# A change to a kernel

A Trainium2 kernel in Tile. Each change is traced through the code before it is run; then its result is given, and at the end why.

## The inputs

From the reference program:

~~~python
D_MODEL = 1024
BATCH = 1
SEQ = 1024
DEPTH = 1
CHUNK = 64
EPS = 1e-6
N_MOD = 6
D_HGRN = 512
D_S5 = 256
D_LRU = 256
D_MIX = D_HGRN + D_S5 + D_LRU
HGRN_HEADS = 4
HGRN_DK = D_HGRN // HGRN_HEADS
S5_GROUP = 16
S5_GROUPS = D_S5 // S5_GROUP
S5_STATE = 64
S5_DT_MIN = 0.001
S5_DT_MAX = 0.1
LRU_BLOCKS = 4
LRU_BLOCK = D_LRU // LRU_BLOCKS
CONV_W = 4
LRU_C = 8.0
PEER_HEADS = 8
N_KEYS = 128
N_EXPERTS = N_KEYS * N_KEYS
PEER_DQ = 256
PEER_TOPK = 16
PEER_BLOCK = 128
IN_COLS = 4 * D_HGRN + D_S5 + 2 * D_LRU
IN_SPLITS = (D_HGRN, 2 * D_HGRN, 3 * D_HGRN, 4 * D_HGRN, 4 * D_HGRN + D_S5, 4 * D_HGRN + D_S5 + D_LRU)
kernel_name = 'hybrid_hgrn2_s5_rglru_peer_adaln'
~~~

The reference program's inputs, by name, type and shape:

~~~text
x: float32 [1, 1024, 1024]
c: float32 [1, 1024]
w_mod: float32 [1, 1024, 6144]
b_mod: float32 [1, 6144]
g_mix: float32 [1, 1024]
w_in: float32 [1, 1024, 2816]
hgrn_lb_logits: float32 [1, 512]
s5_a_re: float32 [1, 16, 64]
s5_a_im: float32 [1, 16, 64]
s5_b_re: float32 [1, 16, 64, 16]
s5_b_im: float32 [1, 16, 64, 16]
s5_c_re: float32 [1, 16, 16, 64]
s5_c_im: float32 [1, 16, 16, 64]
s5_log_dt: float32 [1, 16]
s5_d: float32 [1, 256]
s5_w_glu: float32 [1, 256, 256]
s5_b_glu: float32 [1, 256]
lru_conv_w: float32 [1, 4, 256]
lru_conv_b: float32 [1, 256]
lru_w_a: float32 [1, 4, 64, 64]
lru_b_a: float32 [1, 256]
lru_w_x: float32 [1, 4, 64, 64]
lru_b_x: float32 [1, 256]
lru_lambda: float32 [1, 256]
g_branch: float32 [1, 1024]
w_out: float32 [1, 1024, 1024]
g_ffn: float32 [1, 1024]
peer_w_q: float32 [1, 1024, 2048]
peer_sub_keys: float32 [1, 2, 128, 128]
peer_u: float32 [1, 16384, 1024]
peer_v: float32 [1, 16384, 1024]
g_final: float32 [1024]
~~~

## The kernel

This version passes the check below. Parts that the changes do not touch are left out, as marked.

~~~python
from contextlib import ExitStack
from itertools import chain
import math
import concourse.bass as bass
import concourse.tile as tile
from concourse import mybir
from concourse._compat import with_exitstack
from concourse.masks import make_identity
F32 = mybir.dt.float32
I32 = mybir.dt.int32
U32 = mybir.dt.uint32
U8 = mybir.dt.uint8
F32R = mybir.dt.float32r
AF = mybir.ActivationFunctionType
OP = mybir.AluOpType
AX = mybir.AxisListType
SEQ = 1024
DM = 1024
KT = DM // 128
EPS = 1e-6
BLOCKS = [1, 1, 2, 2, 2]
NTILE = SEQ // 128
DSET = [2, 3, 4, 5]
ND = len(DSET) * 128
TBM = 256
GT = 16
GA = 8
AGB = 3
SB = 4
OB = 6
GK = 2
PS = 3
PH = 1
SG = 4
WB = 6
NQ = 4
UB = 3
UHB = 4
UB = 3
RB = 5
EB = 3
V_DVE = [4, 5, 0, 0, 0, 0, 8, 8]
PLAN = [("F", 0), ("P", 0, None), ("F", 1), ("F", 2), ("F", 3), ("F", 4), ("P", 1, 0), ("P", None, 1), ("D",),
        ("P", 6, None), ("P", 7, 6), ("P", None, 7), ("E",)]
NH = 4
HP = 8
TOPK = 16
NS = HP * TOPK
NK = 128
CANDS = [(a, TOPK // (a + 1)) for a in range(TOPK)]
NCAND = sum(n for _, n in CANDS)
NEG = -3.0e38
COL_Q, COL_F, COL_I, COL_G, COL_U, COL_X, COL_Z = 0, 512, 1024, 1536, 2048, 2304, 2560
VECS = [("c", 8), ("b_mod", 48), ("g_mix", 8), ("g_branch", 8), ("g_ffn", 8), ("hgrn_lb_logits", 4),
# ... lines 55 to 57 left out
def trunk(ctx, tc, x, c, w_mod, b_mod, g_mix, w_in, hgrn_lb_logits, s5_a_re, s5_a_im, s5_b_re, s5_b_im,
# ... lines 59 to 62 left out
    V, S, G, P_, D = nc.vector, nc.scalar, nc.gpsimd, nc.tensor, nc.sync
# ... lines 64 to 69 left out
    keep = ctx.enter_context(tc.tile_pool(name="keep", bufs=1))
    pk_ = ctx.enter_context(tc.tile_pool(name="pk", bufs=2))
    rp = ctx.enter_context(tc.tile_pool(name="rp", bufs=RB))
    rctx, fctx = ExitStack(), ExitStack()
    rows_ = [rp]
    sm = rctx.enter_context(tc.tile_pool(name="sm", bufs=2))
    ps = fctx.enter_context(tc.tile_pool(name="ps", bufs=PS, space=bass.MemoryType.PSUM))
    pg_ = fctx.enter_context(tc.tile_pool(name="pg", bufs=GK, space=bass.MemoryType.PSUM))
    ph = fctx.enter_context(tc.tile_pool(name="ph", bufs=PH, space=bass.MemoryType.PSUM))
    pa = fctx.enter_context(tc.tile_pool(name="pa", bufs=1, space=bass.MemoryType.PSUM))
    const = fctx.enter_context(tc.tile_pool(name="const", bufs=1))
    wp = fctx.enter_context(tc.tile_pool(name="wp", bufs=3))
    hp_ = fctx.enter_context(tc.tile_pool(name="hp", bufs=2))
    pp = fctx.enter_context(tc.tile_pool(name="pp", bufs=1))
    t2 = fctx.enter_context(tc.tile_pool(name="t2", bufs=2))
    gp = fctx.enter_context(tc.tile_pool(name="gp", bufs=1))
    sfp = fctx.enter_context(tc.tile_pool(name="sf", bufs=2))
    def bank():
        return ps.tile([128, 512], F32, name="bank")
    def T4():
        return t2.tile([128, 1024], F32, name="s5", bufs=SB)
    def T2():
        return t2.tile([128, 512], F32, name="t2")
    def TS():
        return T4()[:, 0:512]
    def tile_n(pool, name, shape, n, **kw):
        return pool.tile([128] + shape[:-1] + [TBM], F32, name=name, **kw)[(slice(None),) * len(shape) + (slice(0, n),)]
    def mm(o, l, r, st, sp):
        P_.matmul(o, l, r, start=st, stop=sp)
    ident = keep.tile([128, 128], F32, name="ident")
    make_identity(nc, ident)
    ones = const.tile([128, 128], F32, name="ones")
    V.memset(ones, 1.0)
    epsc = keep.tile([128, 1], F32, name="epsc")
    V.memset(epsc, EPS)
    iof = keep.tile([128, 128], F32, name="iof")
    G.iota(iof, [[1, 128]], base=0, channel_multiplier=0, allow_small_or_imprecise_dtypes=True)
    rows = TS()[:, 0:128]
    V.memset(rows, 0.0)
    col = {}
    r0 = 0
    for nm, n in VECS:
# ... lines 112 to 114 left out
        elif nm in ("s5_a_re", "s5_a_im"):
            ap = ap[0].rearrange("(k two) s -> k (two s)", two=2)
        else:
            ap = ap.rearrange("o (k p) -> (o k) p", p=128)
        S.dma_start(out=rows[r0:r0 + n], in_=ap)
        col[nm] = r0
        r0 += n
    cols = const.tile([128, 128], F32, name="cols")
    b0 = bank()
    P_.transpose(b0[:, 0:128], rows, ident)
    V.tensor_copy(cols, b0[:, 0:128])
    def cv(nm, i=0, n=None):
        a = col[nm] + i
        return cols[:, a:a + (1 if n is None else n)]
    cond = const.tile([128, KT], F32, name="cond")
    S.activation(cond, cv("c", 0, 8), AF.Silu)
    mod = const.tile([128, 48], F32, name="mod")
    def load_w(w, c0):
        t = wp.tile([128, KT, 128], F32, name="w")
        D.dma_start(out=t, in_=w[:, c0:c0 + 128].rearrange("(k p) n -> p k n", p=128))
        return t
    def load_w2(w, k0, c0):
        t = wp.tile([128, 2, 512], F32, name="w")
        D.dma_start(out=t, in_=w[k0 * 128:(k0 + 2) * 128, c0:c0 + 512].rearrange("(k p) n -> p k n", p=128))
        return t
    def mod_rows(a):
        pm = bank()
        for k0 in range(0, KT, 2):
            w = load_w2(w_mod, k0, a * 128)
            for k in range(2):
                mm(pm, cond[:, k0 + k:k0 + k + 1].to_broadcast([128, 128]), w[:, k], k0 + k == 0, k0 + k == KT - 1)
        return pm
    def mod_cols(a):
        pm = mod_rows(a)
        for i in range(4):
            jk = TS()[:, 0:128]
            V.scalar_tensor_tensor(jk, pm[:, i * 128:i * 128 + 128], 1.0, ident, op0=OP.mult, op1=OP.mult,
                                   accum_out=mod[:, a + i:a + i + 1])
        V.tensor_tensor(mod[:, a:a + 4], mod[:, a:a + 4], cv("b_mod", a, 4), OP.add)
    for a in (0, 4, 8, 12):
        mod_cols(a)
    gmod = const.tile([128, KT], F32, name="gmod")
    V.scalar_tensor_tensor(gmod, mod[:, 8:16], 1.0, cv("g_mix", 0, 8), op0=OP.add, op1=OP.mult)
    def load_x(t):
        xt = T4()
        D.dma_start(out=xt, in_=x[t * 128:(t + 1) * 128])
        return xt
    def rstd_rows(ss, n, p=""):
        sm_ = pk_ if p else sfp
        r = sm_.tile([128, 1], F32, name=p + "rs")
        S.activation(r, ss, AF.Sqrt, bias=epsc, scale=1.0 / n)
        r2 = sm_.tile([128, 1], F32, name=p + "rs2")
        V.reciprocal(r2, r)
        return r2
    def rstd_newton(ss, n):
        nw = pk_.tile([128, 3], F32, name="nw")
        a, y, t = [nw[:, i:i + 1] for i in range(3)]
        V.tensor_scalar(a, ss, 1.0 / n, EPS, op0=OP.mult, op1=OP.add)
        V.tensor_single_scalar(t.bitcast(I32), a.bitcast(I32), 1, OP.arith_shift_right)
        V.tensor_scalar(y.bitcast(I32), t.bitcast(I32), -1.0, float(0x5F3759DF), op0=OP.mult, op1=OP.add)
        for _ in range(4):
            V.scalar_tensor_tensor(t, y, a, y, op0=OP.mult, op1=OP.mult)
            V.tensor_scalar(t, t, -0.5, 1.5, op0=OP.mult, op1=OP.add)
            V.tensor_tensor(y, y, t, OP.mult)
        return y
    def sumsq(xt, scr, p=""):
        ss = (pk_ if p else sfp).tile([128, 1], F32, name=p + "ss")
        S.activation(scr, xt, AF.Square, accum_out=ss)
        return ss
    it_ = TS()[:, 0:128].bitcast(I32)
    G.iota(it_, [[1, 128]], base=0, channel_multiplier=0)
    is_ = TS()[:, 0:128].bitcast(I32)
    G.iota(is_, [[0, 128]], base=0, channel_multiplier=1)
# ... lines 188 to 194 left out
    V.scalar_tensor_tensor(xm, xf, 1.0, sf, op0=OP.add, op1=OP.mult)
    masks = const.tile([128, 8, 128], U8, name="masks")
# ... lines 197 to 202 left out
    lbt = const.tile([128, 4, 4], F32, name="lbt")
# ... lines 204 to 208 left out
    lb = const.tile([128, 4], F32, name="lb")
    V.tensor_tensor(lb, lbt[:, 3], lbt[:, 3], OP.subtract)
    lb1 = const.tile([128, 4], F32, name="lb1")
    V.tensor_scalar(lb1, lb, -1.0, 1.0, op0=OP.mult, op1=OP.add)
    bd = const.tile([128, 4, 128], F32, name="bd")
# ... lines 214 to 218 left out
    sp = const.tile([128, 8, 2], F32, name="sp")
# ... lines 220 to 233 left out
    spp = const.tile([128, 2], F32, name="spp")
    spn = const.tile([128, 2], F32, name="spn")
    V.tensor_scalar(spp, sp[:, 7], 8.0, None, op0=OP.mult)
    V.tensor_scalar(spn, sp[:, 7], -8.0, None, op0=OP.mult)
    CW = [6.28125, 0.0019350051879882812, 3.0199159819567e-07]
    MAGIC = 12582912.0
    PI = 3.1415925
    def reduce_angle(a, n, tmp):
        V.tensor_scalar(tmp, a, 1.0 / (2.0 * math.pi), MAGIC, op0=OP.mult, op1=OP.add)
        V.tensor_scalar(tmp, tmp, MAGIC, None, op0=OP.subtract)
        for k in CW:
            V.scalar_tensor_tensor(a, tmp, -k, a, op0=OP.mult, op1=OP.add)
        V.tensor_scalar(a, a, PI, -PI, op0=OP.min, op1=OP.max)
    halfpi = const.tile([128, 1], F32, name="halfpi")
    V.memset(halfpi, math.pi / 2)
    def sincos(s_out, c_out, a, tmp):
        S.activation(s_out, a, AF.Sin)
        S.activation(tmp, a, AF.Abs)
        S.activation(c_out, tmp, AF.Sin, bias=halfpi, scale=-1.0)
    ld = const.tile([8, 2], F32, name="ld")
    S.dma_start(out=ld, in_=s5_log_dt.rearrange("o (k two) -> (o k) two", two=2))
# ... lines 255 to 258 left out
    z5 = const.tile([128, 16, 8], F32, name="z5")
# ... lines 260 to 274 left out
    V.tensor_scalar(nr, abr, 1.0, None, op0=OP.subtract)
# ... lines 276 to 286 left out
        S.dma_start(out=t, in_=a[0].rearrange("(k two) s c -> (two s) k c", two=2))
    bT = const.tile([128, 2, 8, 128], F32, name="bT")
# ... lines 289 to 307 left out
    cT = const.tile([128, 3, 2, 128], F32, name="cT")
# ... lines 309 to 320 left out
    dec = const.tile([128, 8, 128], F32, name="dec")
# ... lines 322 to 324 left out
    G.iota(tau, [[1, 128]], base=1, channel_multiplier=0, allow_small_or_imprecise_dtypes=True)
    rotc = const.tile([128, 8, 128], F32, name="rotc")
    rots = const.tile([128, 8, 128], F32, name="rots")
    for half in range(2):
# ... lines 329 to 335 left out
    wglu = const.tile([128, 2, 256], F32, name="wglu")
    S.dma_start(out=wglu, in_=s5_w_glu[0].rearrange("(k p) n -> p k n", p=128))
    skT = const.tile([128, 2, 128], F32, name="skT")
    sk = TS()[:, 0:256].rearrange("p (a d) -> p a d", a=2)
    S.dma_start(out=sk, in_=peer_sub_keys[0].rearrange("a k d -> k a d"))
# ... lines 341 to 344 left out
    io50 = sm.tile([128, NCAND], F32, name="io50")
    G.iota(io50, [[1, NCAND]], base=0, channel_multiplier=0, allow_small_or_imprecise_dtypes=True)
    state = const.tile([128, NH, 128], F32, name="state")
    V.memset(state, 0.0)
    s5s = const.tile([128, 2, 8], F32, name="s5s")
    V.memset(s5s, 0.0)
    xc_tail = const.tile([128, 2, 3], F32, name="xc_tail")
    V.memset(xc_tail, 0.0)
    lru_h = const.tile([128, 2], F32, name="lru_h")
    V.memset(lru_h, 0.0)
    bcast = {}
    x1d = tc.dram_tile([SEQ, DM], F32, name="x1d")
    h2r = tc.dram_tile([SEQ, DM], F32, name="h2r")
    h2d = tc.dram_tile([128, KT, ND], F32, name="h2d")
    gd = tc.dram_tile([ND // GT, 128, NK, GT], F32, name="gd")
    gff = const.tile([128, KT], F32, name="gff")
    def bc_row(nm, a):
        t = (keep if nm == "gt2" else const).tile([128, DM], F32, name=nm)
        for half in range(2):
            hs = slice(half * 512, half * 512 + 512)
            c0 = a * 128 + half * 512
            br = T2()
            D.dma_start(out=br, in_=b_mod[:, c0:c0 + 512].to_broadcast([128, 512]))
            V.tensor_tensor(t[:, hs], mod_rows(a + 4 * half), br, OP.add)
        bcast[nm] = t
    def late_mod():
        bc_row("gt1", 16)
        for a in (24, 28, 32, 36):
            mod_cols(a)
        V.scalar_tensor_tensor(gff, mod[:, 32:40], 1.0, cv("g_ffn", 0, 8), op0=OP.add, op1=OP.mult)
    def branch_norm(y, ks, n):
        TB = y[0].shape[-1]
        sq = [None] * len(ks)
        pb = bank()
        for i, k in enumerate(ks):
            s_ = TS()[:, 0:TB]
            S.activation(s_, y[k], AF.Square)
            mm(pb[:, 0:TB], ones, s_, i == 0, i == len(ks) - 1)
        r = TS()[:, 0:TB]
        S.activation(r, pb[:, 0:TB], AF.Sqrt, bias=epsc, scale=1.0 / n)
        V.reciprocal(r, r)
        for k in ks:
            V.scalar_tensor_tensor(y[k], y[k], cv("g_branch", k), r, op0=OP.mult, op1=OP.mult)
    def norm_T(xt, hT, j, sc_, sh_):
        xn = T4()
        r = rstd_rows(sumsq(xt, xn), DM)
        S.activation(xn, xt, AF.Copy, scale=r)
        for half in range(2):
            bk = bank()
            for k in range(4):
                kk = 4 * half + k
                P_.transpose(bk[:, k * 128:k * 128 + 128], xn[:, kk * 128:kk * 128 + 128], ident)
            for k in range(4):
                kk = 4 * half + k
                S.activation(hT[:, kk, j * 128:j * 128 + 128], bk[:, k * 128:k * 128 + 128], AF.Identity,
                             bias=sh_[:, kk:kk + 1], scale=sc_[:, kk:kk + 1])
    def front(t0, NT):
        TB = 128 * NT
        hT = tile_n(hp_, "hT", [KT, TB], TB)
        for j in range(NT):
            norm_T(load_x(t0 + j), hT, j, gmod, mod[:, 0:8])
        def proj(c0):
            w = load_w(w_in, c0)
            bk = bank()
            for k in range(KT):
                mm(bk[:, 0:TB], w[:, k], hT[:, k], k == 0, k == KT - 1)
            return bk[:, 0:TB]
        f = tile_n(pp, "f", [NH, TB], TB)
        q = tile_n(pp, "q", [NH, TB], TB)
        kk_ = tile_n(pp, "kk_", [NH, TB], TB)
        v = pp.tile([128, TBM // 128, 512], F32, name="v")
        u = tile_n(pp, "u", [2, TB], TB)
        xc = pp.tile([128, 2, TBM + 3], F32, name="xc")[:, :, 0:TB + 3]
# ... lines 418 to 420 left out
        for h in range(NH):
            S.activation(f[:, h], f[:, h], AF.Identity, bias=lb[:, h:h + 1], scale=lb1[:, h:h + 1])
        S.activation(kk_, f, AF.Identity, bias=ones[:, 0:1], scale=-1.0)
        for h in range(NH):
            S.activation(q[:, h], proj(COL_Q + 128 * h), AF.Silu)
        vb = [bank() for _ in range(NT)]
        for k0 in range(0, KT, 2):
            w = load_w2(w_in, k0, COL_I)
            for j in range(NT):
                for k in range(2):
                    mm(vb[j], hT[:, k0 + k, j * 128:j * 128 + 128], w[:, k], k0 + k == 0, k0 + k == KT - 1)
        for j in range(NT):
            S.copy(v[:, j], vb[j])
        V.tensor_copy(xc[:, :, 0:3], xc_tail)
# ... lines 435 to 441 left out
        E_ = G if t0 > 0 else V
        def s5_parts():
            ys = tile_n(t2, "ys", [2, TB], TB, bufs=1)
            for cc in range(NT):
                cs_ = slice(cc * 128, cc * 128 + 128)
                for qg in range(2):
                    yield
                    kq = slice(4 * qg, 4 * qg + 4)
                    w = T4().rearrange("p (r k t) -> p r k t", r=2, k=4)
                    x_ = T4().rearrange("p (r k t) -> p r k t", r=2, k=4)
                    pb = [bank().rearrange("p (k t) -> p k t", k=4) for _ in range(2)]
                    for j in range(4):
                        for ri in range(2):
                            mm(pb[ri][:, j], bT[:, ri, 4 * qg + j], u[:, qg, cs_], True, True)
                    rc = rotc[:, kq].unsqueeze(1).to_broadcast([128, 2, 4, 128])
                    rs = rots[:, kq].unsqueeze(1).to_broadcast([128, 2, 4, 128])
# ... lines 458 to 479 left out
                    V.scalar_tensor_tensor(ys[:, qg, cs_], u[:, qg, cs_], cv("s5_d", qg), py[:, 0:128],
                                           op0=OP.mult, op1=OP.add)
            yield
            S.activation(ys, ys, AF.Gelu_apprx_tanh)
            for qo in range(2):
                pg = bank()
                for qi in range(2):
                    mm(pg[:, 0:TB], wglu[:, qi, qo * 128:qo * 128 + 128], ys[:, qi], qi == 0, qi == 1)
                S.activation(u[:, qo], pg[:, 0:TB], AF.Sigmoid, bias=cv("s5_b_glu", qo))
            V.tensor_tensor(u, u, ys, OP.mult)
        def lru_parts():
# ... lines 491 to 494 left out
            for i in range(2):
                V.tensor_scalar(xv[:, i], xc[:, i, 0:TB], cv("lru_conv_w", i), cv("lru_conv_b", i),
                                op0=OP.mult, op1=OP.add)
                for w in range(1, 4):
                    V.scalar_tensor_tensor(xv[:, i], xc[:, i, w:w + TB], cv("lru_conv_w", 2 * w + i), xv[:, i],
                                           op0=OP.mult, op1=OP.add)
            yield
            for i in range(2):
                pg = bank()
                mm(pg[:, 0:TB], bd[:, i], xv[:, i], True, True)
                mm(pg[:, TB:2 * TB], bd[:, 2 + i], xv[:, i], True, True)
                S.activation(ga[:, i], pg[:, 0:TB], AF.Sigmoid, bias=cv("lru_b_a", i))
                S.activation(gi[:, i], pg[:, TB:2 * TB], AF.Sigmoid, bias=cv("lru_b_x", i))
            for i in range(2):
                S.activation(aw[:, i], ga[:, i], AF.Tanh, scale=spp[:, i:i + 1])
                S.activation(ga[:, i], ga[:, i], AF.Exp, scale=spn[:, i:i + 1])
            yield
            V.tensor_tensor(gi, gi, xv, OP.mult)
            S.activation(xv, ga, AF.Square)
# ... lines 514 to 519 left out
            V.tensor_tensor(zg, xv, zg, OP.mult)
            yield
        yh = f
        cks = [slice(cc * 128, cc * 128 + 128) for cc in range(NT)]
        scT = []
        for cc in range(NT):
            sc_ = t2.tile([128, NH, 128], F32, name="scT", bufs=2)
            G.memset(sc_, 0.0)
            scT.append(sc_)
        def level(m):
            for cc in range(NT):
                pk = ph.tile([128, NH, 128], F32, name="pk")
                for h in range(NH):
                    mm(pk[:, h], kk_[:, h, cks[cc]], q[:, h, cks[cc]], True, True)
                V.copy_predicated(scT[cc], masks[:, m].unsqueeze(1).to_broadcast([128, NH, 128]), pk)
        parts = chain(lru_parts(), s5_parts())
        level(0)
        next(parts, None)
        V.tensor_tensor(q, q, f, OP.mult)
        pr = f
        for m in range(7):
            level(m + 1)
            next(parts, None)
            bs = 1 << m
            n = TB // (2 * bs)
            qv = q.rearrange("p h (n e b) -> p h n e b", e=2, b=bs)[:, :, :, 1]
            kv = kk_.rearrange("p h (n e b) -> p h n e b", e=2, b=bs)[:, :, :, 0]
            prv = pr.rearrange("p h (n e) -> p h n e", e=2)
            prn = sfp.tile([128, NH, TBM // (2 * bs)], F32, name=f"pr{m}", bufs=1)[:, :, 0:n]
            if bs == 1:
                qv, kv = qv[:, :, :, 0], kv[:, :, :, 0]
                V.tensor_tensor(qv, qv, prv[:, :, :, 0], OP.mult)
                V.tensor_tensor(kv, kv, prv[:, :, :, 1], OP.mult)
            else:
                V.tensor_tensor(qv, qv, prv[:, :, :, 0].unsqueeze(3).to_broadcast([128, NH, n, bs]), OP.mult)
                V.tensor_tensor(kv, kv, prv[:, :, :, 1].unsqueeze(3).to_broadcast([128, NH, n, bs]), OP.mult)
            V.tensor_tensor(prn, prv[:, :, :, 0], prv[:, :, :, 1], OP.mult)
            pr = prn
        for cc in range(NT):
            cs_ = cks[cc]
            po = bank()
            for h in range(NH):
                hs = slice(h * 128, h * 128 + 128)
                mm(po[:, hs], v[:, cc, hs], scT[cc][:, h], True, False)
                mm(po[:, hs], state[:, h], q[:, h, cs_], False, True)
            pt = bank()
            for h in range(NH):
                P_.transpose(pt[:, h * 128:h * 128 + 128], kk_[:, h, cs_], ident)
            kt = T2()
            S.copy(kt, pt)
            pst = bank()
            for h in range(NH):
                hs = slice(h * 128, h * 128 + 128)
                mm(pst[:, hs], kt[:, hs], v[:, cc, hs], True, True)
            for h in range(NH):
                V.scalar_tensor_tensor(state[:, h], state[:, h], pr[:, h, cc:cc + 1], pst[:, h * 128:h * 128 + 128],
# ... lines 576 to 579 left out
            S.copy(o_, po)
            pn = bank()
            mm(pn, ones, sq, True, True)
            rn = T2()
            S.activation(rn, pn, AF.Sqrt, bias=epsc, scale=1.0 / 128)
            V.reciprocal(rn, rn)
            V.tensor_tensor(yh[:, :, cs_], o_.rearrange("p (h t) -> p h t", h=NH),
                            rn.rearrange("p (h t) -> p h t", h=NH), OP.mult)
        for _ in parts:
            pass
        g = tile_n(pp, "q", [NH, TB], TB)
        for h in range(NH):
            S.activation(g[:, h], proj(COL_G + 128 * h), AF.Silu)
        V.tensor_tensor(yh, yh, g, OP.mult)
        y = [yh[:, h] for h in range(NH)] + [u[:, i] for i in range(2)] + [zg[:, i] for i in range(2)]
        if t0 == 0:
            late_mod()
        branch_norm(y, [0, 1, 2, 3], 512)
        branch_norm(y, [4, 5], 256)
        branch_norm(y, [6, 7], 256)
        xts = [load_x(t0 + j) for j in range(NT)]
        for half in range(2):
            po = [bank() for _ in range(NT)]
            for k0 in range(0, KT, 2):
                w = load_w2(w_out, k0, half * 512)
                for j in range(NT):
                    for k in range(2):
                        mm(po[j], y[k0 + k][:, j * 128:j * 128 + 128], w[:, k], k0 + k == 0, k0 + k == KT - 1)
            hs = slice(half * 512, half * 512 + 512)
            for j in range(NT):
                t = T2()
                V.tensor_tensor(t, po[j], bcast["gt1"][:, hs], OP.mult)
                V.tensor_tensor(xts[j][:, hs], xts[j][:, hs], t, OP.add)
        h2s = []
        h2T = tile_n(hp_, "hT", [KT, TB], TB)
        for j in range(NT):
            D.dma_start(out=x1d[(t0 + j) * 128:(t0 + j + 1) * 128], in_=xts[j])
            norm_T(xts[j], h2T, j, gff, mod[:, 24:32])
            if t0 + j in DSET:
                tk = DSET.index(t0 + j) * 128
                D.dma_start(out=h2d[:, :, tk:tk + 128], in_=h2T[:, :, j * 128:j * 128 + 128])
                h2s.append(None)
                continue
            h2 = T4()
            for half in range(2):
                bk = bank()
                for k in range(4):
                    kk = 4 * half + k
                    P_.transpose(bk[:, k * 128:k * 128 + 128], h2T[:, kk, j * 128:j * 128 + 128], ident)
                S.copy(h2[:, half * 512:half * 512 + 512], bk)
            D.dma_start(out=h2r[(t0 + j) * 128:(t0 + j + 1) * 128], in_=h2)
            h2s.append(None)
        vals = [sm.tile([128, 16, TOPK], F32, name="vals", bufs=2) for _ in range(NT)]
        inds = [sm.tile([128, 16, TOPK], U32, name="inds", bufs=2) for _ in range(NT)]
        for hpi in range(2 * HP):
            w = load_w(w_q, hpi * 128)
            bk = bank()
            for k in range(KT):
                mm(bk[:, 0:TB], w[:, k], h2T[:, k], k == 0, k == KT - 1)
            qT = t2.tile([128, TBM], F32, name="qT", bufs=2)[:, 0:TB]
            S.copy(qT, bk[:, 0:TB])
            bs = bank()
            for j in range(NT):
                mm(bs[:, j * 128:j * 128 + 128], qT[:, j * 128:j * 128 + 128], skT[:, hpi % 2], True, True)
            sc = t2.tile([128, TBM], F32, name="sc", bufs=2)[:, 0:TB]
            S.copy(sc, bs[:, 0:TB])
            for j in range(NT):
                sj = sc[:, j * 128:j * 128 + 128]
                top16(vals[j][:, hpi], inds[j][:, hpi], sj, 128)
        res = []
        for j in range(NT):
            res.append(route(vals[j], inds[j], E_, t0 + j in DSET))
            if t0 + j in DSET:
                gates(DSET.index(t0 + j), res[-1][0])
        return h2s, res
    def top16(vo, io, s_, n):
        rest = sm.tile([128, n], F32, name=f"rest{n}")
        V.max(vo[:, 0:8], s_)
        V.max_index(io[:, 0:8], vo[:, 0:8], s_)
        V.match_replace(rest, vo[:, 0:8], s_, NEG)
        V.max(vo[:, 8:16], rest)
        V.max_index(io[:, 8:16], vo[:, 8:16], rest)
    def route(vals, inds, E_, dense):
        vv = vals.rearrange("p (h e) k -> p h e k", e=2)
        fi = sm.tile([128, 16, TOPK], F32, name="fi", bufs=1)
        V.tensor_copy(fi, inds)
        fv = fi.rearrange("p (h e) k -> p h e k", e=2)
        V.tensor_scalar(fv[:, :, 0], fv[:, :, 0], float(NK), None, op0=OP.mult)
        cand = sm.tile([128, HP, NCAND], F32, name="cand", bufs=1)
        cidx = sm.tile([128, HP, NCAND], F32, name="cidx", bufs=1)
        o = 0
        for a, n in CANDS:
            if n > 1:
                for dst, s_ in ((cand, vv), (cidx, fv)):
                    V.tensor_tensor(dst[:, :, o:o + n], s_[:, :, 1, 0:n],
                                    s_[:, :, 0, a:a + 1].to_broadcast([128, HP, n]), OP.add)
                o += n
        m = NCAND - o
        for dst, s_ in ((cand, vv), (cidx, fv)):
            V.tensor_tensor(dst[:, :, o:], s_[:, :, 0, TOPK - m:], s_[:, :, 1, 0:1].to_broadcast([128, HP, m]), OP.add)
        best = sm.tile([128, HP, TOPK], F32, name="best", bufs=1)
        pos = sm.tile([128, HP, TOPK], U32, name="pos", bufs=1)
        for h in range(HP):
            top16(best[:, h], pos[:, h], cand[:, h], NCAND)
        pf = sm.tile([128, HP, TOPK], F32, name="pf", bufs=1)
        V.tensor_copy(pf, pos)
        ef = sm.tile([128, HP, TOPK], F32, name="ef", bufs=1)
        for h in range(HP):
            oh = sm.tile([128, TOPK, NCAND], F32, name="oh", bufs=1)
            V.tensor_tensor(oh, io50.unsqueeze(1).to_broadcast([128, TOPK, NCAND]),
                            pf[:, h].unsqueeze(2).to_broadcast([128, TOPK, NCAND]), OP.is_equal)
            E_.tensor_tensor(oh, oh, cidx[:, h].unsqueeze(1).to_broadcast([128, TOPK, NCAND]), OP.mult)
            V.tensor_reduce(ef[:, h], oh, AX.X, OP.add)
        eid = (sm if dense else pk_).tile([128, HP * TOPK], I32, name="pos" if dense else "eid", bufs=1 if dense else EB)
        V.tensor_copy(eid, ef.rearrange("p h k -> p (h k)"))
        gate = (sm if dense else pk_).tile([128, HP, TOPK], F32, name="pf" if dense else "gate", bufs=1 if dense else EB)
        V.tensor_tensor(gate, best, best[:, :, 0:1].to_broadcast([128, HP, TOPK]), OP.subtract)
        S.activation(gate, gate, AF.Exp)
        if dense:
            ti = sm.tile([128, 2, NS], I32, name="fi", bufs=1)
        gs = sm.tile([128, HP], F32, name="gs")
        V.tensor_reduce(gs, gate, AX.X, OP.add)
        V.reciprocal(gs, gs)
        V.tensor_tensor(gate, gate, gs.unsqueeze(2).to_broadcast([128, HP, TOPK]), OP.mult)
        if not dense:
            return eid, gate
        V.tensor_single_scalar(ti[:, 0], eid, 7, OP.arith_shift_right)
        V.tensor_single_scalar(ti[:, 1], eid, 127, OP.bitwise_and)
        tf = sm.tile([128, HP, NCAND], F32, name="cand", bufs=1).rearrange("p h n -> p (h n)")[:, 0:2 * NS]
        tf = tf.rearrange("p (a s) -> p a s", a=2)
        V.tensor_copy(tf, ti)
        bk = pg_.tile([128, 4, 128], F32, name="gk")
        P_.transpose(bk[:, 0], tf[:, 0], ident)
        P_.transpose(bk[:, 1], tf[:, 1], ident)
        P_.transpose(bk[:, 2], gate.rearrange("p h k -> p (h k)"), ident)
        tT = gp.tile([128, 3, NS], F32, name="tT", bufs=len(DSET))
        S.copy(tT, bk[:, 0:3])
        S.activation(tT[:, 1], bk[:, 1], AF.Copy, scale=-1.0)
        return tT, None
    class Tok:
        pass
    def u_start(t, h2, eid, gate):
        o = Tok()
        o.t, o.h2, o.eid, o.gate = t, h2, eid, gate
        o.act = pk_.tile([128, NS], F32, name="act", bufs=3)
        if t not in DSET:
            o.h2 = pk_.tile([128, DM], F32, name="h2", bufs=1)
            S.dma_start(out=o.h2, in_=h2r[t * 128:(t + 1) * 128])
        return o
    def gates(j, tT):
        for c in range(128 // GT):
            stg = gp.tile([128, NK, GT], F32, name="stg", bufs=1)
            for q in range(GT // 4):
                pg = pg_.tile([128, 4, 128], F32, name="gk")
                for i in range(4):
                    t = c * GT + q * 4 + i
                    ts = slice(t, t + 1)
                    o2 = gp.tile([128, 128], F32, name="o2", bufs=OB)
                    S.activation(o2, iof, AF.Abs, bias=tT[:, 1, ts])
                    S.activation(o2, o2, AF.Relu, bias=ones[:, 0:1], scale=-1.0)
                    o1 = gp.tile([128, 128], F32, name="o1", bufs=OB)
                    V.tensor_scalar(o1, iof, tT[:, 0, ts], tT[:, 2, ts], op0=OP.is_equal, op1=OP.mult)
                    mm(pg[:, i], o2, o1, True, True)
                S.copy(stg[:, :, q * 4:q * 4 + 4].rearrange("p a t -> p t a"), pg)
            D.dma_start(out=gd[j * (128 // GT) + c], in_=stg)
    def dense():
        fctx.close()
        rctx.close()
        dv = ctx.enter_context(tc.tile_pool(name="dv", bufs=2))
        nt = len(DSET)
        dk = ctx.enter_context(tc.tile_pool(name="dk", bufs=1))
        dp = ctx.enter_context(tc.tile_pool(name="dp", bufs=2))
        dps = ctx.enter_context(tc.tile_pool(name="dps", bufs=2, space=bass.MemoryType.PSUM))
        acc = dk.tile([128, nt, DM], F32, name="acc")
        QW = DM // NQ
        hh = dk.tile([128, KT, ND], F32R, name="hh")
        hl = dk.tile([128, KT, ND], F32R, name="hl")
        for k in range(KT):
            hr = dp.tile([128, ND], F32, name="ag", bufs=AGB)
# ... lines 759 to 762 left out
        for g in range(NK):
            rs_ = slice(g * 128, g * 128 + 128)
            un = dp.tile([128, DM], F32, name="un", bufs=UB)
            D.dma_start(out=un, in_=u_tab[rs_])
            if g % GA == 0:
                gt = dp.tile([128, ND // GT, GA, GT], F32, name="gt")
                D.dma_start(out=gt, in_=gd[:, :, g:g + GA].rearrange("c p a t -> p c a t"))
            us = []
            for half in range(2):
                uh = dp.tile([128, 4, 128], F32R, name="uh", bufs=UHB)
                ul = dp.tile([128, 4, 128], F32R, name="ul", bufs=UHB)
                us.append((uh, ul))
                bk = dps.tile([128, 4, 128], F32, name="T")
                for k in range(4):
                    kk = 4 * half + k
                    P_.transpose(bk[:, k], un[:, kk * 128:kk * 128 + 128], ident)
                S.copy(uh, bk)
                V.tensor_tensor(ul, bk, uh.bitcast(F32), OP.subtract)
            pA = dps.tile([128, 512], F32, name="A")[:, 0:ND]
            for k in range(KT):
                uh, ul = us[k // 4]
                mm(pA, uh[:, k % 4], hh[:, k], k == 0, False)
                mm(pA, ul[:, k % 4], hh[:, k], False, False)
                mm(pA, uh[:, k % 4], hl[:, k], False, k == KT - 1)
            ag = dp.tile([128, ND], F32, name="ag", bufs=AGB)
            S.activation(ag, pA, AF.Gelu_apprx_tanh)
            agv = ag.rearrange("p (c t) -> p c t", t=GT)
            V.tensor_tensor(agv, agv, gt[:, :, g % GA], OP.mult)
            w = dp.tile([128, 2, ND], F32R, name="w", bufs=WB)
            S.copy(w[:, 0], ag)
            V.tensor_tensor(w[:, 1], ag, w[:, 0].bitcast(F32), OP.subtract)
            ws.append(w)
            if len(ws) < SG:
                continue
            g0 = g + 1 - SG
            for qd in range(NQ):
                qs = slice(qd * QW, qd * QW + QW)
                vn = dv.tile([128, SG, QW], F32, name="vn", bufs=UB)
                D.dma_start(out=vn, in_=v_tab[g0 * 128:(g + 1) * 128, qs].rearrange("(e p) d -> p e d", p=128))
                vh = dv.tile([128, SG, QW], F32R, name="vh")
                S.copy(vh, vn)
                vl = dv.tile([128, SG, QW], F32R, name="vl")
                G.tensor_tensor(vl, vn, vh.bitcast(F32), OP.subtract)
                for j0 in range(0, nt, 2):
                    pv = dps.tile([128, 2, QW], F32, name="V", bufs=4)
                    for j in range(2):
                        js = slice((j0 + j) * 128, (j0 + j) * 128 + 128)
                        for e in range(SG):
                            mm(pv[:, j], ws[e][:, 0, js], vh[:, e], e == 0, False)
                            mm(pv[:, j], ws[e][:, 0, js], vl[:, e], False, False)
                            mm(pv[:, j], ws[e][:, 1, js], vh[:, e], False, e == SG - 1)
                    a = acc[:, j0:j0 + 2, qs]
                    if g0 == 0:
                        V.tensor_copy(a, pv)
                    else:
                        V.tensor_tensor(a, a, pv, OP.add)
            ws = []
        dense.end = acc, dp, dv
    def dense_end():
        acc, dp, dv = dense.end
        QW = DM // NQ
        for j in range(len(DSET)):
            tmp = dp.tile([128, DM], F32, name="un", bufs=UB)
            V.tensor_tensor(tmp, acc[:, j], bcast["gt2"], OP.mult)
            finish(DSET[j], tmp, lambda: dv.tile([128, DM], F32, name="vn", bufs=UB))
    def u_slot(o, k):
        ur = rows_[0].tile([128, DM], F32, name="row")
        G.indirect_dma_start(out=ur, out_offset=None, in_=u_tab,
                             in_offset=bass.IndirectOffsetOnAxis(ap=o.eid[:, k:k + 1], axis=0))
        V.scalar_tensor_tensor(ur, ur, 1.0, o.h2, op0=OP.mult, op1=OP.mult, accum_out=o.act[:, k:k + 1])
    def v_start(o):
        o.wgt = pk_.tile([128, NS], F32, name="wgt")
        S.activation(o.wgt, o.act, AF.Gelu_apprx_tanh)
        V.tensor_tensor(o.wgt, o.wgt, o.gate.rearrange("p h k -> p (h k)"), OP.mult)
        o.acc = pa.tile([128, DM], F32, name="acc") if V_DVE[o.t] < 8 else None
        o.fin = pk_.tile([128, DM], F32, name="fin", bufs=1)
        on_dve = lambda k: k % 8 < V_DVE[o.t]
        o.dv = on_dve
        o.on_pe = [k for k in range(NS) if not on_dve(k)]
        o.on_dve = [k for k in range(NS) if on_dve(k)]
    def v_slot(o, k):
        vr = rows_[0].tile([128, DM], F32, name="row")
        G.indirect_dma_start(out=vr, out_offset=None, in_=v_tab,
                             in_offset=bass.IndirectOffsetOnAxis(ap=o.eid[:, k:k + 1], axis=0))
        if o.dv(k):
            if k == o.on_dve[0]:
                V.tensor_scalar(o.fin, vr, o.wgt[:, k:k + 1], None, op0=OP.mult)
            else:
                V.scalar_tensor_tensor(o.fin, vr, o.wgt[:, k:k + 1], o.fin, op0=OP.mult, op1=OP.add)
            return
        dg = pk_.tile([128, 128], F32, name="dg", bufs=2)
        S.activation(dg, ident, AF.Copy, scale=o.wgt[:, k:k + 1])
        for half in range(2):
            hs = slice(half * 512, half * 512 + 512)
            mm(o.acc[:, hs], dg, vr[:, hs], k == o.on_pe[0], k == o.on_pe[-1])
    def v_end(o):
        t, tmp = o.t, o.fin
        if o.acc is not None:
            V.tensor_tensor(tmp, tmp, o.acc, OP.add)
        V.tensor_tensor(tmp, tmp, bcast["gt2"], OP.mult)
        finish(t, tmp, lambda: rows_[0].tile([128, DM], F32, name="row"))
    def finish(t, tmp, row):
        xt, gfin = row(), row()
        S.dma_start(out=gfin, in_=g_final.rearrange("(o d) -> o d", o=1).to_broadcast([128, DM]))
        S.dma_start(out=xt, in_=x1d[t * 128:(t + 1) * 128])
        V.tensor_tensor(tmp, tmp, xt, OP.add)
        r = rstd_newton(sumsq(tmp, xt, "f"), DM)
        V.scalar_tensor_tensor(tmp, tmp, r, gfin, op0=OP.mult, op1=OP.mult)
        S.dma_start(out=out[t * 128:(t + 1) * 128], in_=tmp)
    blocks, t0 = [], 0
    for n in BLOCKS:
        blocks.append((t0, n))
        t0 += n
    toks = {}
    def run_front(b):
        t0, n = blocks[b]
        h2s, res = front(t0, n)
        for j in range(n):
            toks[t0 + j] = (t0 + j, h2s[j], *res[j])
        if b == 0:
            bc_row("gt2", 40)
    def phase(tu, tv):
        o = v = None
        if tu is not None:
            o = toks[tu] = u_start(*toks[tu])
        if tv is not None:
            v = toks[tv]
            v_start(v)
        for k in range(NS):
            if o is not None:
                u_slot(o, k)
            if v is not None:
                v_slot(v, k)
        if v is not None:
            v_end(v)
    for step in PLAN:
        if step[0] == "F":
            run_front(step[1])
        elif step[0] == "D":
            dense()
        elif step[0] == "E":
            dense_end()
        else:
            phase(step[1], step[2])
_INS = ['x', 'c', 'w_mod', 'b_mod', 'g_mix', 'w_in', 'hgrn_lb_logits', 's5_a_re', 's5_a_im', 's5_b_re', 's5_b_im',
# ... lines 908 to 910 left out
_OUTS = [((1, 1024, 1024), 'float32')]
def kernel(**inputs):
# ... lines 913 to 919 left out
    for name in _INS:
        a = _np.ascontiguousarray(inputs[name])
        arrays[f"in_{name}_dram"] = a
        args.append(nc.dram_tensor(f"in_{name}_dram", a.shape, _mybir.dt.from_np(a.dtype), kind="ExternalInput").ap())
    for i, (shape, dtype) in enumerate(_OUTS):
        dt = _mybir.dt.from_np(_np.dtype(dtype))
        args.append(nc.dram_tensor(f"out_{i}_dram", shape, dt, kind="ExternalOutput").ap())
    with _tile.TileContext(nc, schedule_with_timeline_sim=True) as tc:
        trunk(tc, *args)
    r = _run(nc, [arrays], core_ids=[0])
# ... lines 930 to 932 left out
~~~

## The check

Each version is built for the chip and then run in the instruction-level simulator with its race detector on. The run must end, and the outputs must be finite and agree with the reference within bounds. A version can fail by a data race, a semaphore race, a deadlock, NaN or inf, wrong values, a read of memory that it has not written, or a refusal by the build. The simulator fills memory that was never written with NaN and refuses most reads of bytes that still belong to an earlier tile. Tile gives a tile its slot at its first write; tiles of one tag take their slots in the order in which the code first writes them, while other ready work may be reordered; a deadlock over slots is found when the kernel is built. The race detector takes semaphore waits and drains, with what follows from them, as order. Queue order serves between TensorE's matmuls and transposes, except in the row-tile case below; on another engine it does not order a compute instruction's write after an earlier compute instruction's read, whatever the distance. It also counts as data races, when nothing orders them, two engines on one PSUM bank and 32-partition quadrant, reads included; two matmuls from different row tiles of one tiling mode into one bank and quadrant; and two Pool instructions in which different Q7 cores both read or both write the same 16 partitions, the cores being counted from each operand's start partition. A wait on an engine's compute instruction covers its earlier compute instructions. Most reads of SBUF or PSUM bytes last written under another tensor's name are refused, padding included.

## Change 1, to the kernel above

~~~diff
--- before.py
+++ after.py
@@ -27,21 +27,20 @@
 GA = 8
 AGB = 3
 SB = 4
-OB = 6
+OB = 2
 GK = 2
 PS = 3
 PH = 1
+PW = 2
+DEFER = ()
 SG = 4
 WB = 6
 NQ = 4
-UB = 3
 UHB = 4
 UB = 3
 RB = 5
 EB = 3
-V_DVE = [4, 5, 0, 0, 0, 0, 8, 8]
-PLAN = [("F", 0), ("P", 0, None), ("F", 1), ("F", 2), ("F", 3), ("F", 4), ("P", 1, 0), ("P", None, 1), ("D",),
-        ("P", 6, None), ("P", 7, 6), ("P", None, 7), ("E",)]
+PLAN = [("F", 0), ("P", 0, None), ("F", 1), ("F", 2), ("F", 3), ("F", 4), ("P", 1, 0), ("D",), ("P", 6, 1), ("P", 7, 6), ("P", None, 7), ("E",)]
 NH = 4
 HP = 8
 TOPK = 16
@@ -76,7 +75,7 @@
     ps = fctx.enter_context(tc.tile_pool(name="ps", bufs=PS, space=bass.MemoryType.PSUM))
     pg_ = fctx.enter_context(tc.tile_pool(name="pg", bufs=GK, space=bass.MemoryType.PSUM))
     ph = fctx.enter_context(tc.tile_pool(name="ph", bufs=PH, space=bass.MemoryType.PSUM))
-    pa = fctx.enter_context(tc.tile_pool(name="pa", bufs=1, space=bass.MemoryType.PSUM))
+    pw = fctx.enter_context(tc.tile_pool(name="pw", bufs=PW, space=bass.MemoryType.PSUM))
     const = fctx.enter_context(tc.tile_pool(name="const", bufs=1))
     wp = fctx.enter_context(tc.tile_pool(name="wp", bufs=3))
     hp_ = fctx.enter_context(tc.tile_pool(name="hp", bufs=2))
@@ -398,11 +397,13 @@
                 kk = 4 * half + k
                 S.activation(hT[:, kk, j * 128:j * 128 + 128], bk[:, k * 128:k * 128 + 128], AF.Identity,
                              bias=sh_[:, kk:kk + 1], scale=sc_[:, kk:kk + 1])
+    later, side = [], []
     def front(t0, NT):
         TB = 128 * NT
         hT = tile_n(hp_, "hT", [KT, TB], TB)
         for j in range(NT):
             norm_T(load_x(t0 + j), hT, j, gmod, mod[:, 0:8])
+        steps = [0]
         def proj(c0):
             w = load_w(w_in, c0)
             bk = bank()
@@ -527,6 +528,10 @@
             G.memset(sc_, 0.0)
             scT.append(sc_)
         def level(m):
+            for _ in range(2):
+                if side and side[0].gi_frame is not None and steps[0] < 16:
+                    next(side[0])
+                    steps[0] += 1
             for cc in range(NT):
                 pk = ph.tile([128, NH, 128], F32, name="pk")
                 for h in range(NH):
@@ -610,7 +615,6 @@
                 t = T2()
                 V.tensor_tensor(t, po[j], bcast["gt1"][:, hs], OP.mult)
                 V.tensor_tensor(xts[j][:, hs], xts[j][:, hs], t, OP.add)
-        h2s = []
         h2T = tile_n(hp_, "hT", [KT, TB], TB)
         for j in range(NT):
             D.dma_start(out=x1d[(t0 + j) * 128:(t0 + j + 1) * 128], in_=xts[j])
@@ -618,7 +622,6 @@
             if t0 + j in DSET:
                 tk = DSET.index(t0 + j) * 128
                 D.dma_start(out=h2d[:, :, tk:tk + 128], in_=h2T[:, :, j * 128:j * 128 + 128])
-                h2s.append(None)
                 continue
             h2 = T4()
             for half in range(2):
@@ -628,17 +631,19 @@
                     P_.transpose(bk[:, k * 128:k * 128 + 128], h2T[:, kk, j * 128:j * 128 + 128], ident)
                 S.copy(h2[:, half * 512:half * 512 + 512], bk)
             D.dma_start(out=h2r[(t0 + j) * 128:(t0 + j + 1) * 128], in_=h2)
-            h2s.append(None)
+        return h2T
+    def product_keys(t0, NT, h2T):
+        TB = 128 * NT
         vals = [sm.tile([128, 16, TOPK], F32, name="vals", bufs=2) for _ in range(NT)]
         inds = [sm.tile([128, 16, TOPK], U32, name="inds", bufs=2) for _ in range(NT)]
         for hpi in range(2 * HP):
             w = load_w(w_q, hpi * 128)
-            bk = bank()
+            bk = pw.tile([128, 512], F32, name="wq")
+            bs = bk[:, 256:512]
             for k in range(KT):
                 mm(bk[:, 0:TB], w[:, k], h2T[:, k], k == 0, k == KT - 1)
             qT = t2.tile([128, TBM], F32, name="qT", bufs=2)[:, 0:TB]
             S.copy(qT, bk[:, 0:TB])
-            bs = bank()
             for j in range(NT):
                 mm(bs[:, j * 128:j * 128 + 128], qT[:, j * 128:j * 128 + 128], skT[:, hpi % 2], True, True)
             sc = t2.tile([128, TBM], F32, name="sc", bufs=2)[:, 0:TB]
@@ -646,12 +651,17 @@
             for j in range(NT):
                 sj = sc[:, j * 128:j * 128 + 128]
                 top16(vals[j][:, hpi], inds[j][:, hpi], sj, 128)
+            yield
+        E_ = G if t0 > 0 else V
         res = []
+        while later:
+            gates(*later.pop(0))
         for j in range(NT):
-            res.append(route(vals[j], inds[j], E_, t0 + j in DSET))
+            res.append(route(vals[j], inds[j], E_, DSET.index(t0 + j) if t0 + j in DSET else None))
             if t0 + j in DSET:
-                gates(DSET.index(t0 + j), res[-1][0])
-        return h2s, res
+                later.append((DSET.index(t0 + j), res[-1][0]))
+        for j in range(NT):
+            toks[t0 + j] = (t0 + j, None, *res[j])
     def top16(vo, io, s_, n):
         rest = sm.tile([128, n], F32, name=f"rest{n}")
         V.max(vo[:, 0:8], s_)
@@ -659,7 +669,8 @@
         V.match_replace(rest, vo[:, 0:8], s_, NEG)
         V.max(vo[:, 8:16], rest)
         V.max_index(io[:, 8:16], vo[:, 8:16], rest)
-    def route(vals, inds, E_, dense):
+    def route(vals, inds, E_, j):
+        dense = j is not None
         vv = vals.rearrange("p (h e) k -> p h e k", e=2)
         fi = sm.tile([128, 16, TOPK], F32, name="fi", bufs=1)
         V.tensor_copy(fi, inds)
@@ -714,7 +725,6 @@
         P_.transpose(bk[:, 2], gate.rearrange("p h k -> p (h k)"), ident)
         tT = gp.tile([128, 3, NS], F32, name="tT", bufs=len(DSET))
         S.copy(tT, bk[:, 0:3])
-        S.activation(tT[:, 1], bk[:, 1], AF.Copy, scale=-1.0)
         return tT, None
     class Tok:
         pass
@@ -731,15 +741,13 @@
             stg = gp.tile([128, NK, GT], F32, name="stg", bufs=1)
             for q in range(GT // 4):
                 pg = pg_.tile([128, 4, 128], F32, name="gk")
+                t4 = slice(c * GT + q * 4, c * GT + q * 4 + 4)
+                oh = gp.tile([128, 2, 4, 128], F32, name="oh2", bufs=OB)
+                V.tensor_tensor(oh, iof.unsqueeze(1).unsqueeze(1).to_broadcast([128, 2, 4, 128]),
+                                tT[:, 0:2, t4].unsqueeze(3).to_broadcast([128, 2, 4, 128]), OP.is_equal)
+                G.tensor_tensor(oh[:, 0], oh[:, 0], tT[:, 2, t4].unsqueeze(2).to_broadcast([128, 4, 128]), OP.mult)
                 for i in range(4):
-                    t = c * GT + q * 4 + i
-                    ts = slice(t, t + 1)
-                    o2 = gp.tile([128, 128], F32, name="o2", bufs=OB)
-                    S.activation(o2, iof, AF.Abs, bias=tT[:, 1, ts])
-                    S.activation(o2, o2, AF.Relu, bias=ones[:, 0:1], scale=-1.0)
-                    o1 = gp.tile([128, 128], F32, name="o1", bufs=OB)
-                    V.tensor_scalar(o1, iof, tT[:, 0, ts], tT[:, 2, ts], op0=OP.is_equal, op1=OP.mult)
-                    mm(pg[:, i], o2, o1, True, True)
+                    mm(pg[:, i], oh[:, 1, i], oh[:, 0, i], True, True)
                 S.copy(stg[:, :, q * 4:q * 4 + 4].rearrange("p a t -> p t a"), pg)
             D.dma_start(out=gd[j * (128 // GT) + c], in_=stg)
     def dense():
@@ -834,31 +842,17 @@
         o.wgt = pk_.tile([128, NS], F32, name="wgt")
         S.activation(o.wgt, o.act, AF.Gelu_apprx_tanh)
         V.tensor_tensor(o.wgt, o.wgt, o.gate.rearrange("p h k -> p (h k)"), OP.mult)
-        o.acc = pa.tile([128, DM], F32, name="acc") if V_DVE[o.t] < 8 else None
         o.fin = pk_.tile([128, DM], F32, name="fin", bufs=1)
-        on_dve = lambda k: k % 8 < V_DVE[o.t]
-        o.dv = on_dve
-        o.on_pe = [k for k in range(NS) if not on_dve(k)]
-        o.on_dve = [k for k in range(NS) if on_dve(k)]
     def v_slot(o, k):
         vr = rows_[0].tile([128, DM], F32, name="row")
         G.indirect_dma_start(out=vr, out_offset=None, in_=v_tab,
                              in_offset=bass.IndirectOffsetOnAxis(ap=o.eid[:, k:k + 1], axis=0))
-        if o.dv(k):
-            if k == o.on_dve[0]:
-                V.tensor_scalar(o.fin, vr, o.wgt[:, k:k + 1], None, op0=OP.mult)
-            else:
-                V.scalar_tensor_tensor(o.fin, vr, o.wgt[:, k:k + 1], o.fin, op0=OP.mult, op1=OP.add)
-            return
-        dg = pk_.tile([128, 128], F32, name="dg", bufs=2)
-        S.activation(dg, ident, AF.Copy, scale=o.wgt[:, k:k + 1])
-        for half in range(2):
-            hs = slice(half * 512, half * 512 + 512)
-            mm(o.acc[:, hs], dg, vr[:, hs], k == o.on_pe[0], k == o.on_pe[-1])
+        if k == 0:
+            V.tensor_scalar(o.fin, vr, o.wgt[:, k:k + 1], None, op0=OP.mult)
+        else:
+            V.scalar_tensor_tensor(o.fin, vr, o.wgt[:, k:k + 1], o.fin, op0=OP.mult, op1=OP.add)
     def v_end(o):
         t, tmp = o.t, o.fin
-        if o.acc is not None:
-            V.tensor_tensor(tmp, tmp, o.acc, OP.add)
         V.tensor_tensor(tmp, tmp, bcast["gt2"], OP.mult)
         finish(t, tmp, lambda: rows_[0].tile([128, DM], F32, name="row"))
     def finish(t, tmp, row):
@@ -874,11 +868,18 @@
         blocks.append((t0, n))
         t0 += n
     toks = {}
+    def drain(side):
+        for g in side:
+            for _ in g:
+                pass
+        side.clear()
     def run_front(b):
         t0, n = blocks[b]
-        h2s, res = front(t0, n)
-        for j in range(n):
-            toks[t0 + j] = (t0 + j, h2s[j], *res[j])
+        h2T = front(t0, n)
+        drain(side)
+        side[:] = [product_keys(t0, n, h2T)]
+        if b not in DEFER:
+            drain(side)
         if b == 0:
             bc_row("gt2", 40)
     def phase(tu, tv):
~~~

### Trace

1. The diff in order.
 - Constants: `OB` 6 to 2, new `PW = 2` and `DEFER = ()`, duplicate `UB` dropped, `V_DVE` dropped. `PLAN` loses `("P", None, 1)` and turns `("P", 6, None)` into `("P", 6, 1)` after `("D",)`.
 - Pools: `pa` (PSUM) is replaced by `pw`.
 - `front`: new lists `later, side` before it and `steps` in it; `level` may advance a generator; `h2s` goes; it returns `h2T`.
 - `product_keys`: a generator holding the key search. It uses tile `wq` with `bs = bk[:, 256:512]`, postponed `gates`, and writes `toks`.
 - `route`: takes `j`; the negation of `tT[:, 1]` goes.
 - `gates`: one `oh2` tile, one Vector compare and one Pool multiply per four tokens.
 - `v_start`, `v_slot`, `v_end`: the TensorE path and `o.acc` go.
 - `drain` and `run_front` drive the generator.

2. PSUM space. `ps` 3 banks, `pg_` 2, `ph` 1 (`[128, 4, 128]` F32 = 2048 B). `pa` held one `[128, 1024]` F32 tile, 4096 B = 2 banks; `pw` holds 2 x 2048 B = 2 banks. The sum is 8 both before and after. At `dense`, `fctx.close()` covers `pw`, since it is entered through `fctx`; then `dps` takes T 2, A 2 and V 4 (`[128, 2, 256]` F32 = 2048 B) = 8. It fits.

3. Does the generator ever interleave with `front`? `run_front(0)`: `front` runs with `side == []`, so `if side and ...` is false at every `level`. Then `drain(side)` does nothing, `side[:]` takes one generator, `0 not in ()` is true, and `drain` runs it to the end and clears the list. Blocks 1 to 4 behave alike. So the emission order is `front`, then the whole of `product_keys`. `toks` and `drain` are bound in `trunk` before the `PLAN` loop calls anything. `steps` stays 0.

4. One bank for two products. For `hpi = 0`, TB = 256: eight matmuls accumulate in columns 0:256, the first with start true. `S.copy(qT, bk[:, 0:TB])` reads them. The next matmuls write columns 256:384 and 384:512 and take `qT` as operand.
 Could a start flag clear bits that an open group needs? The PSUM page of the Trainium skill says a first matmul clears the bits, not the data, of the whole bank in the quadrants it writes. The group in 0:256 was closed at k = 7, and nothing adds to it afterwards; the two later products are single matmuls with start and stop both true, so the second's clear harms nothing.
 Could ScalarE read the bank while TensorE writes it? The `bs` matmuls need `qT`, hence the finished copy. `S.copy(sc, bs[:, 0:TB])` reads both products and waits for both. `hpi = 2` returns to the first slot after that copy has released it. With TB = 128, `bs[:, 0:128]` is columns 256:384, the same argument. No conflict is left.

5. Postponed gates. `BLOCKS` gives tokens 0; 1; 2,3; 4,5; 6,7. Block 2: `later` is empty, routes 2 and 3 append (0, tT) and (1, tT). Block 3: pops both and runs `gates(0)`, `gates(1)`, then appends 2 and 3. Block 4: pops these before routing 6 and 7. Thus all four `gd` ranges are written before `dense` reads them, and the list ends empty. `tT` has `bufs=len(DSET)` = 4 for exactly four tiles, so the longer life takes no slot away. The borrowed `sm` tags (`pos`, `pf`, `fi`, `cand`) are not read by `gates`. `gk` rotates two slots in code order, each released by the copy that reads it.

6. Values in `gates`. `S.copy(tT, bk[:, 0:3])` now leaves row index, column index and gate, unsigned; the old minus sign served the removed Abs bias. For c = 0, q = 0, `t4` = 0:4; a middle trip c = 4, q = 2 gives 72:76; the last c = 7, q = 3 gives 124:128.
 Shapes: `iof` becomes [128,1,1,128], `tT[:, 0:2, t4]` becomes [128,2,4,1]; both broadcast to [128,2,4,128]. `oh[s,a,t,n]` is 1 where n equals the index. `oh[:, 0]` is multiplied by the gate of [128,4,1]. The matmul yields sum over s of `oh[s,1,i,m] * oh[s,0,i,n]`: rows by column index, columns by row index times gate, which is what `o2`, `o1` gave. The indices are integers below 128, for which the equality is exact, as the former `tT[:, 0]` compare already required.

7. Are those operands legal? The Vector compare has partition plus three free dimensions; the printed `qv` products with `[128, NH, n, bs]` have the same count. The Pool multiply reads and writes SBUF only: `oh2` and `tT` are both in `gp`. All operands start at partition 0, so each Q7 core stays on its own 16 partitions against its Pool neighbours. Order from Vector compare to Pool multiply to TensorE, and from TensorE back to the next writer of the slot, runs through tracked tiles. In `oh2`, matmuls read both halves; `oh[:, 1]` is covered by the Vector write, `oh[:, 0]` by the Pool write. No unwritten bytes are read.

8. SBUF space. `o1` and `o2` took 2 x 6 x 512 = 6 KiB; `oh2` takes 2 x 4 KiB = 8 KiB; `dg` gave back 1 KiB. Growth is about 1 KiB in the front stage, and the dense stage shrinks. The total cannot be formed, because pool lines are left out.

9. `v_slot`. Trip k = 0 writes all of `o.fin` by `tensor_scalar`; k = 1, 64 and 127 add `vr * wgt[k]` in place. Before, `fin` plus `acc` was the sum of the same 128 terms, so only rounding order differs. `v_end` reads a fully written `fin`. No printed line still names `V_DVE`, `o.acc`, `pa` or `h2s`; `u_start` replaces the `None` in `h2` for tokens outside `DSET`, and phases use only 0, 1, 6, 7.

10. Slots over the new `PLAN`: is there a cycle? `eid` and `gate` have EB = 3 and are written in order 0, 1, 6, 7. Token 7 takes token 0's slot, which is free after `("P", 1, 0)`. That phase needs nothing of token 7, so its work can go ahead while route 7 waits; and it stands before `("D",)`, whose pools need route 7 finished. Token 1's slot now lives to `("P", 6, 1)`, but nobody asks for it: only four tiles exist. `act` (3): 7 takes 0's slot, read last at `v_start(0)`. `wgt` (2): 6 takes 0's. `h2` and `fin` (1 each) follow 0, 1, 6, 7 in sequence: `fin` of 6 waits for the output store of 1, and nothing of token 1 waits on 6's v phase.
 `row` (5): per k one u row and one v row, each freed by its Vector op; `finish` holds two. No cycle appears.

11. Reads after `dense`. `v_start(1)` reads `act` and `gate` in `pk_`, and `bcast["gt2"]` is in `keep`; both pools outlive `fctx`. `rp` too belongs to `ctx`. `x1d` row 1 and `h2r` row 6 were stored in F1 and F4. Token 1 is outside `DSET`, so `dense_end` does not write its output rows.

12. Weighing. The riskiest new access is `bs = bk[:, 256:512]`, sharing a bank with the first product; the line `S.copy(qT, bk[:, 0:TB])`, whose result those matmuls consume, closes it. Second come the 1 KiB of SBUF growth and the lines left out (`s5_parts`, `lru_parts`, parts of `dense`). No fault was met; the version is expected to pass.

Verdict before the run: it passes the check (chance of passing: 88 in 100).

### Result

The version passed the check.

## Why change 1 passed

A near version produced NaN or inf:

~~~text
output 0 (1, 1024, 1024): relative error nan (under 2e-2 is asked for); farthest at (0, 128, 0): nan for -0.054148703813552856; 131072 of 1048576 elements are not finite
~~~

From that version to this one:

~~~diff
--- before.py
+++ after.py
@@ -28,20 +28,18 @@
 AGB = 3
 SB = 4
-OB = 6
+OB = 2
 GK = 2
 PS = 3
 PH = 1
 PW = 2
-DEFER = (1, 2)
+DEFER = ()
 SG = 4
-O2_DVE = (2, 3)
 WB = 6
 NQ = 4
-UB = 3
 UHB = 4
 UB = 3
 RB = 5
 EB = 3
-PLAN = [("F", 0), ("P", 0, None), ("F", 1), ("F", 2), ("F", 3), ("F", 4), ("P", 1, 0), ("D",), ("P", 6, None), ("P", 7, 6), ("P", None, 7), ("E",)]
+PLAN = [("F", 0), ("P", 0, None), ("F", 1), ("F", 2), ("F", 3), ("F", 4), ("P", 1, 0), ("D",), ("P", 6, 1), ("P", 7, 6), ("P", None, 7), ("E",)]
 NH = 4
 HP = 8
@@ -728,6 +726,4 @@
         tT = gp.tile([128, 3, NS], F32, name="tT", bufs=len(DSET))
         S.copy(tT, bk[:, 0:3])
-        if j not in O2_DVE:
-            S.activation(tT[:, 1], bk[:, 1], AF.Copy, scale=-1.0)
         return tT, None
     class Tok:
@@ -746,16 +742,11 @@
             for q in range(GT // 4):
                 pg = pg_.tile([128, 4, 128], F32, name="gk")
+                t4 = slice(c * GT + q * 4, c * GT + q * 4 + 4)
+                oh = gp.tile([128, 2, 4, 128], F32, name="oh2", bufs=OB)
+                V.tensor_tensor(oh, iof.unsqueeze(1).unsqueeze(1).to_broadcast([128, 2, 4, 128]),
+                                tT[:, 0:2, t4].unsqueeze(3).to_broadcast([128, 2, 4, 128]), OP.is_equal)
+                G.tensor_tensor(oh[:, 0], oh[:, 0], tT[:, 2, t4].unsqueeze(2).to_broadcast([128, 4, 128]), OP.mult)
                 for i in range(4):
-                    t = c * GT + q * 4 + i
-                    ts = slice(t, t + 1)
-                    o2 = gp.tile([128, 128], F32, name="o2", bufs=OB)
-                    if j in O2_DVE:
-                        V.tensor_scalar(o2, iof, tT[:, 1, ts], None, op0=OP.is_equal)
-                    else:
-                        S.activation(o2, iof, AF.Abs, bias=tT[:, 1, ts])
-                        S.activation(o2, o2, AF.Relu, bias=ones[:, 0:1], scale=-1.0)
-                    o1 = gp.tile([128, 128], F32, name="o1", bufs=OB)
-                    V.tensor_scalar(o1, iof, tT[:, 0, ts], tT[:, 2, ts], op0=OP.is_equal, op1=OP.mult)
-                    mm(pg[:, i], o2, o1, True, True)
+                    mm(pg[:, i], oh[:, 1, i], oh[:, 0, i], True, True)
                 S.copy(stg[:, :, q * 4:q * 4 + 4].rearrange("p a t -> p t a"), pg)
             D.dma_start(out=gd[j * (128 // GT) + c], in_=stg)
~~~

The place that could break is `PLAN`: every row tile outside `DSET` needs one v phase, because for such a tile only `v_end` calls `finish`, which stores `out[t * 128:(t + 1) * 128]` (`dense_end` calls it only for the tiles in `DSET`). The edit removes `("P", None, 1)`. The second number of `("P", 6, 1)` puts it back: `phase(6, 1)` runs `v_start`, 128 `v_slot` trips and `v_end` for tile 1. Tiles 0, 1, 6, 7 thus get v phases in `("P", 1, 0)`, `("P", 6, 1)`, `("P", 7, 6)`, `("P", None, 7)`, and `dense_end` stores 2 to 5: all eight. The old kernel was protected by `("P", None, 1)`.

The near version has `("P", 6, None)` and no entry whose second number is 1. Its rows 128 to 255 are never stored. The message fits: farthest at `(0, 128, 0)`, and 131072 = 128 x 1024 non-finite elements, one row tile. The deciding rule comes from the code; that unwritten memory holds NaN comes from the check. The near version's other differences, in `gates`, `route` and the constants such as `DEFER` and `OB`, are not needed for the message.

Moving the phase past `("D",)` is safe since `pk_`, `rp` and `keep` are entered on `ctx`, not on the closed `fctx` or `rctx`.

On a chip. No chip run of this version is shown, and a pass in the simulator leaves that open.

The trace in hindsight. Steps 10 and 11 decided it: they carry token 1 to `("P", 6, 1)`, check that its `act`, `gate` and `x1d` data live past `dense`, and note that `dense_end` does not write its rows. What is missing is the explicit list of which entry stores each of the eight row tiles, the very count the near version fails; step 12 names the shared `wq` bank as riskiest instead. Steps 8 and 12 leave doubts on SBUF growth and the left-out lines; the pass settles both for the build and simulator.

To carry over. When a change merges or removes entries of a phase list, list for each output tile the entry that stores it, and check that the pools its data sit in are still open there.
